# A change to a kernel

A Trainium2 kernel in raw Bass. Each change is traced through the code before it is run; then its result is given, and at the end why.

## The inputs

From the reference program:

~~~python
D_MODEL = 1024
BATCH = 1
SEQ = 1024
DEPTH = 1
CTX_LEN = 256
GRID_W = 64
D_MIX = D_MODEL
HEAD_DIM = 64
D_ATTN = D_MIX // 2
N_Q_HEADS = D_ATTN // HEAD_DIM
N_KV_HEADS = 2
Q_PER_KV = N_Q_HEADS // N_KV_HEADS
D_KV = N_KV_HEADS * HEAD_DIM
D_LRU = D_MIX - D_ATTN
LRU_BLOCKS = 8
LRU_BLOCK = D_LRU // LRU_BLOCKS
CONV_W = 4
CONV_PAD_LEFT = 2
RG_C = 8.0
ROPE_THETA = 10000.0
ROPE_FREQS = HEAD_DIM // 4
Q_BLOCK = 128
D_IN = D_ATTN + 2 * D_KV + 2 * D_LRU
PEER_HEADS = 8
PEER_NKEYS = 128
PEER_N = PEER_NKEYS * PEER_NKEYS
PEER_DKEY = 256
PEER_TOPK = 16
PEER_CHUNK = 128
N_MOD = 6
EPS = 1e-6
kernel_name = "hybrid_rglru_gqa_peer_prefix_dit"
_drawn_inputs = setup_inputs
def setup_inputs(seed: int = 0) -> dict:
    key = jax.random.key(seed)
    ks = jax.random.split(key, 26)
    f32 = jnp.float32
    def nrm(k, shape, scale):
        return jax.random.normal(k, shape, f32) * scale
    def gain(k, n):
        return 1.0 + 0.02 * jax.random.normal(k, (DEPTH, n), f32)
    a0 = jax.random.uniform(ks[25], (DEPTH, 2, D_LRU), f32, 0.9, 0.999)
    rg_lambda = jnp.log(a0) - jnp.log1p(-a0)
    return {
        "x": nrm(ks[0], (BATCH, SEQ, D_MODEL), 1.0),
        "c": nrm(ks[1], (BATCH, D_MODEL), 1.0),
        "ctx": nrm(ks[2], (BATCH, CTX_LEN, D_MODEL), 1.0),
        "c_ctx": nrm(ks[3], (D_MODEL,), 1.0),
        "w_mod": nrm(ks[4], (DEPTH, D_MODEL, N_MOD * D_MODEL), 0.5 * D_MODEL ** -0.5),
        "b_mod": nrm(ks[5], (DEPTH, N_MOD * D_MODEL), 0.01),
        "g_pre_mix": gain(ks[6], D_MODEL),
        "g_post_mix": gain(ks[7], D_MODEL),
        "g_pre_ffn": gain(ks[8], D_MODEL),
        "g_post_ffn": gain(ks[9], D_MODEL),
        "w_in": nrm(ks[10], (DEPTH, D_MODEL, D_IN), D_MODEL ** -0.5),
        "q_norm_g": gain(ks[11], HEAD_DIM),
        "k_norm_g": gain(ks[12], HEAD_DIM),
        "conv_w": nrm(ks[13], (DEPTH, CONV_W, D_LRU), CONV_W ** -0.5),
        "conv_b": nrm(ks[14], (DEPTH, D_LRU), 0.01),
        "rg_wa": nrm(ks[15], (DEPTH, 2, LRU_BLOCKS, LRU_BLOCK, LRU_BLOCK), LRU_BLOCK ** -0.5),
        "rg_ba": nrm(ks[16], (DEPTH, 2, D_LRU), 0.01),
        "rg_wi": nrm(ks[17], (DEPTH, 2, LRU_BLOCKS, LRU_BLOCK, LRU_BLOCK), LRU_BLOCK ** -0.5),
        "rg_bi": nrm(ks[18], (DEPTH, 2, D_LRU), 0.01),
        "rg_lambda": rg_lambda,
        "w_out": nrm(ks[19], (DEPTH, D_MIX, D_MODEL), D_MIX ** -0.5),
        "peer_wq": nrm(ks[20], (DEPTH, D_MODEL, PEER_HEADS * PEER_DKEY), D_MODEL ** -0.5),
        "peer_subkeys": nrm(ks[21], (DEPTH, PEER_HEADS, 2, PEER_NKEYS, PEER_DKEY // 2), (PEER_DKEY // 2) ** -0.5),
        "peer_u": nrm(ks[22], (DEPTH, PEER_N, D_MODEL), D_MODEL ** -0.5),
        "peer_v": nrm(ks[23], (DEPTH, PEER_N, D_MODEL), D_MODEL ** -0.5),
    }
def setup_inputs(seed=0):
    import zlib
    import numpy as np
    out = dict(_drawn_inputs(seed))
    spreads = {}
    factors = {'g_post_ffn': 8.0, 'q_norm_g': 8.0, 'k_norm_g': 8.0, 'rg_ba': 8.0, 'rg_bi': 6.926}
    for name, (base, spread) in spreads.items():
        noise = np.random.default_rng([zlib.crc32(name.encode()), seed]).standard_normal(out[name].shape)
        drawn = base * np.exp(spread * noise) if base else spread * noise
        out[name] = __import__('jax').numpy.asarray(drawn.astype(out[name].dtype))
    for name, factor in factors.items():
        out[name] = (out[name] * factor).astype(out[name].dtype)
    return out
~~~

## The kernel

This version passes the check below. Parts that the changes do not touch are left out, as marked.

~~~python
from contextlib import ExitStack
import numpy as np
import concourse.bass as bass
from concourse import mybir
ALU = mybir.AluOpType
ACT = mybir.ActivationFunctionType
AX = mybir.AxisListType.X
F32 = mybir.dt.float32
U32 = mybir.dt.uint32
P = 128
D = 1024
KT = D // P
SEQ, CTX = 1024, 256
GRID_W = 64
NX, NC_ = SEQ // P, CTX // P
NTOK = NX + NC_
HD = 64
NQ, NKV = 8, 2
D_ATTN = NQ * HD
D_KV = NKV * HD
D_LRU = 512
LF = D_LRU // P
# ... lines 23 to 25 left out
GAP = 3
XLW = PADL + CTX + GAP + SEQ + 1
LW = CTX + GAP + SEQ
RG_C = 8.0
# ... lines 30 to 35 stand in the diff
QUADS, QP = 4, 32
# ... lines 37 to 42 left out
LEAD, TAIL = 60, 4
RUN = 4
# ... lines 45 to 50 left out
COLS_AHEAD = 8
# ... lines 52 to 54 left out
class Chain:
    def __init__(self, eng, sem):
        self.eng, self.sem, self.k = eng, sem, 0
    def step(self, ins):
        self.k += 1
        return ins.then_inc(self.sem, 1)
    def sync(self):
        self.eng.wait_ge(self.sem, self.k)
    def link(self, ins):
        self.step(ins)
        self.sync()
# ... lines 66 to 68 left out
def layer(nc, t):
    with ExitStack() as ctx:
        def sb(name, shape, dt=F32):
            return ctx.enter_context(nc.sbuf_tensor(name, shape, dt))
        def sem(name):
            return ctx.enter_context(nc.semaphore(name))
        ident = sb("ident", [P, P])
        wbig = sb("wbig", [P, KT * 2048])
        KVL, ZQ = KT * (2 * D_KV + D_LRU), KT * 512
# ... lines 78 to 80 left out
        bd = wbig[:, KVL + 2 * ZQ:KVL + 2 * ZQ + 16 * P].rearrange("p (j n) -> p j n", j=16)
        wq = wbig[:, :].rearrange("p (t n) -> p t n", t=KT)
        skT = sb("skT", [P, 2 * PH, NK])
        kT = sb("kT", [P, NKV, KEYS])
        v = sb("v", [P, NTOK, D_KV])
        rows = sb("rows", [P, D])
        G1, A2, B2, G2 = (32 * i for i in range(4))
        one_a2 = sb("one_a2", [P, 1])
# ... lines 89 to 94 left out
        lrub = sb("lrub", [P, 2, 2, LF])
        lam = sb("lam", [P, 2, LF])
        lt = sb("lt", [P, 5, 2 * LF])
        lruk = sb("lruk", [P, 2 * LF])
        ARENA = 28752
        arena = sb("arena", [P, ARENA])
        at = [0]
        def view(n, *dims):
            assert at[0] + n <= ARENA, at[0] + n
            a = arena[:, at[0]:at[0] + n]
            at[0] += n
            if dims:
                names = "abcd"[:len(dims)]
                a = a.rearrange("p (%s) -> p %s" % (" ".join(names), " ".join(names)),
                                **dict(zip(names, dims)))
            return a
        XL = view(LF * XLW, LF, XLW)
        Z = view(LF * SEQ, LF, SEQ)
        lru_at = at[0]
        xp = view(2 * D, 2, D)
# ... lines 115 to 138 stand in the diff
        def hf(f):
            return cu0 if f % 2 else hf0
        at[0] = 0
        wm_lo = view(4 * 2048, 4, 2048)
# ... lines 143 to 152 stand in the diff
        at[0] = ATT_AT
        acc = view(8 * 512, 8, 512)
        at[0] = ATT_AT
        pr = view(KEYS)
        pT = view(KEYS, NTOK, P)
        qc = view(4 * P, 4, P)
        lc = view(4 * P, 4, P)
        att = view(4 * P, 4, P)
        at[0] = 0
# ... lines 162 to 167 left out
        sel = view(SELS * QP, SELS, QP)
        hot = view(2 * QP)
        wT = view(P)
        idxf = view(P)
# ... lines 172 to 180 stand in the diff
        oneh = mix.rearrange("p (h k a) -> p h k a", h=4, k=TOPK)
        ixu = sb("ixu", [P, PH, 2, TOPK], U32)
        posu = sb("posu", [P, PH, TOPK], U32)
        idx_new = sb("idx_new", [P, SLOTS], U32)
# ... lines 185 to 187 left out
        psum = ctx.enter_context(nc.psum_tensor("psum", [P, 8 * 512], F32))
        def bank(b, n=1):
            return psum[:, 512 * b:512 * (b + n)]
# ... lines 191 to 198 left out
        def similar(u, i):
            return bank(2 * u + i // 4)[:, (i % 4) * NK:(i % 4 + 1) * NK]
# ... lines 201 to 214 left out
        q_scr = nc.dram_tensor("q_scr", (NX, P, 4 * P), F32, kind="Internal").ap()
        l_scr = nc.dram_tensor("l_scr", (LF, P, SEQ), F32, kind="Internal").ap()
        S = {n: sem(n) for n in (
            "consts_made", "vec_chain", "act_chain", "pool_chain", "c_loaded", "bmod_loaded", "gcol_loaded",
            "gains_loaded", "wm_loaded0", "wm_loaded1", "wm_loaded2", "wm_loaded3", "wm_used", "sub_loaded",
            "rows_ready", "acc_zeroed", "acc_loaded", "staged_in0", "staged_in1", "mod_summed", "mod_rows", "mod_out",
            "silu_ready", "tanh_c", "g1_ready", "a2_ready", "b2_ready", "g2_ready",
            "modT_ready", "row_out", "modc_ready", "kvl_loaded", "w_q_loaded", "w_z_loaded", "x_loaded", "x_sq",
# ... lines 223 to 238 left out
        def wait(eng, name, val):
            if isinstance(val, int) and val <= 0:
                return
            eng.wait_ge(S[name], val)
        @block.sync
        def _(sp):
            for i, name in enumerate(("c", "c_ctx")):
                sp.dma_start(ccol[:, i, :], t[name].rearrange("(p t) -> p t", p=P)).then_inc(S["c_loaded"], 16)
            sp.dma_start(bmod[0:1, :], t["b_mod"][:, 0:2 * D]).then_inc(S["bmod_loaded"], 16)
            wmv = t["w_mod"].rearrange("(p t) n -> p t n", p=P)
            for i in range(4):
                dst = (wm_lo, wm_hi)[i // 2][:, 2 * (i % 2):2 * (i % 2) + 2, :]
# ... lines 251 to 256 stand in the diff
            sp.dma_start(cosr, t["cos"]).then_inc(S["tab_loaded"], 16)
            sp.dma_start(sinr, t["sin"]).then_inc(S["tab_loaded"], 16)
            for i, name in enumerate(("q_norm_g", "k_norm_g")):
                sp.dma_start(gq[:, i, :], t[name].broadcast_to([P, HD])).then_inc(S["tab_loaded"], 16)
# ... lines 261 to 265 left out
            sp.dma_start(w_q, w_inv[:, :, 0:D_ATTN]).then_inc(S["w_q_loaded"], 16)
# ... lines 267 to 275 stand in the diff
            sp.wait_ge(S["bd_zeroed"], 1)
            for d in range(2):
                for g, w in enumerate(("rg_wa", "rg_wi")):
                    for b in range(2):
# ... lines 280 to 286 stand in the diff
            load_x_pair(2)
            store_q(0)
            load_x_pair(3)
# ... lines 290 to 308 stand in the diff
            sp.dma_start(wq[:, KT - 1, :], wqv[:, KT - 1, :]).then_inc(S["wq_last"], 16)
            sp.wait_ge(S["lru_i"], 2 * LF)
            sp.dma_start(wo, t["w_out"].rearrange("(t p) n -> p t n", p=P)).then_inc(S["wo_loaded"], 16)
            store_l(LF - 1)
            def load_front(n):
                sp.wait_ge(S["scores_ready"], NQ * n)
                sp.dma_start(qc, q_scr[bass.ds(n, 1)].rearrange("o p (j c) -> (o p) j c", j=4))\
                    .then_inc(S["q_loaded"], 16)
# ... lines 317 to 319 left out
            def load_x(n):
                wait(sp, "xm_moved", n)
# ... lines 322 to 343 left out
            sp.wait_ge(S["out_stored"], 16 * NX)
            sp.wait_ge(S["q_stored"], 16 * NX)
        @block.gpsimd
        def _(pool):
# ... lines 348 to 351 left out
            nc.gpsimd.memset(sil32, 0.0)
# ... lines 353 to 360 stand in the diff
            pool.wait_ge(S["wm_used"], 1)
            for lo, hi in ((0, PADL), (PADL + CTX, PADL + CTX + GAP), (XLW - 1, XLW)):
# ... lines 363 to 369 stand in the diff
                pool.dma_start(staged[:, i % 2], wml[:, t0:t0 + 2, 512 * (n + 4):512 * (n + 4) + 512])\
# ... lines 371 to 383 left out
            pool.sem_inc(S["mod_summed"], 1)
# ... lines 385 to 388 left out
            pool.wait_ge(S["q_stored"], 16 * NX)
            ch.link(nc.gpsimd.memset(hot, 0.0))
            nc.gpsimd.memset(hot[:, QP - 1:QP], 1.0).then_inc(S["hot_made"], 1)
# ... lines 392 to 457 left out
        def _(act):
# ... lines 459 to 461 left out
            A(csil, ccol, ACT.Tanh, scale=0.5).then_inc(S["tanh_c"], 1)
            def x_norm(m):
                act.wait_ge(S["x_loaded"], 16 * m + 16)
                ch.link(A(junk, xp[:, 0, :], ACT.Square, accum_out=small[:, 0:1]))
                A(junk, xp[:, 1, :], ACT.Square, accum_out=small[:, 1:2]).then_inc(S["x_sq"], 1)
                act.wait_ge(S["x_var"], m + 1)
                A(small[:, 2:4], small[:, 2:4], ACT.Sqrt).then_inc(S["x_sd"], 1)
            def x_mod(m, latent):
# ... lines 470 to 476 stand in the diff
                lo = 0 if latent else D_ATTN
                for tt in range(2):
                    n = 2 * m + tt
                    act.wait_ge(S["qkv_ready"], n + 1)
                    wait(act, "rot_ready", n)
# ... lines 482 to 487 stand in the diff
                                act.wait_ge(S["lru_ready"], LF * m + f + 1)
                                dst = XL[:, f, bass.ds(m * 256 + (PADL + GAP), 256)] if latent \
                                    else XL[:, f, PADL:PADL + CTX]
                            else:
# ... lines 492 to 497 stand in the diff
                        A(qst, bank(4), ACT.Copy).then_inc(S["q_staged"], 1)
                    if tt == 0 and more:
                        x_norm(m + 1)
                    if tt == 0 and m > 1:
# ... lines 502 to 506 left out
            def z_square(m):
                wait(act, "z_done", m - 1)
                act.wait_ge(S["lz_out"], LF + 2 * LF * m)
                A(zt, Z[:, :, 256 * m - 256:256 * m], ACT.Square, scale=GELU_C ** 0.5).then_inc(S["z_sq"], 1)
# ... lines 511 to 516 stand in the diff
            x_mod(0, False)
            pair(0, False, True)
            act.wait_ge(S["lam_abs"], 1)
# ... lines 520 to 554 stand in the diff
                wait(act, "pt_ready", n * ATT_T + 3 * h)
                A(pr, psum[:, score_at(n):score_at(n) + KEYS], ACT.Exp, scale=HD ** -0.5, bias=small[:, a:a + 1],
                  accum_out=small[:, b:b + 1]).then_inc(S["probs_ready"], 1)
            def attention(n, early, cols):
                probs(n, 0)
                for h in range(NQ):
# ... lines 561 to 569 left out
                    act.wait_ge(S["pv_ready"], n * NQ + h + 1)
# ... lines 571 to 573 left out
            def post(n, cols):
                cols(OUT_AT + 6)
                act.wait_ge(S["out_half"], 2 * n + 2)
                A(sq, psum[:, 0:D], ACT.Square, accum_out=small[:, 48:49]).then_inc(S["mix_sq"], 1)
                A(mix, psum[:, 0:D], ACT.Copy)
                act.wait_ge(S["mix_var"], n + 1)
                A(small[:, 49:50], small[:, 49:50], ACT.Sqrt).then_inc(S["mix_sd"], 1)
# ... lines 581 to 629 left out
            def square_sum(c, s_done):
                act.wait_ge(S["s_ready"], s_done)
                act.wait_ge(S["ffn_out"], c + 1)
                A(sq, ff, ACT.Square, accum_out=small[:, 52:53]).then_inc(S["ffn_sq"], 1)
            def root(c):
                act.wait_ge(S["ffn_var"], c + 1)
                A(small[:, 53:54], small[:, 53:54], ACT.Sqrt).then_inc(S["ffn_sd"], 1)
            def gelu(c):
                act.wait_ge(S["gelu_in"], c + 1)
                A(gx, gx, ACT.Tanh, scale=GELU_K).then_inc(S["gelu_tanh"], 1)
# ... lines 640 to 650 left out
            def move_pT(h, g):
                l, k = 3 * h + g, 4 if g < 2 else 2
                act.wait_ge(S["pt_ready"], l + 1)
                A(pT[:, 4 * g:4 * g + k, :], bank(6 + l % 2)[:, 0:k * P], ACT.Copy).then_inc(S["pt_out"], 1)
            def move_pv(h):
# ... lines 656 to 688 stand in the diff
            attention(1, True, none)
# ... lines 690 to 695 left out
            for k in range(NX - 2):
                made = [LEAD]
                def cols(b):
                    hi = min(LEAD + b // RUN * RUN + COLS_AHEAD, SLOTS)
# ... lines 700 to 714 left out
        def _(dve):
# ... lines 716 to 723 left out
            def x_norm(m):
# ... lines 725 to 730 left out
                ch.step(V.tensor_scalar(xp[:, 0, :], xp[:, 0, :], small[:, 4:5], None, ALU.mult))
                V.tensor_scalar(xp[:, 1, :], xp[:, 1, :], small[:, 5:6], None, ALU.mult)\
                    .then_inc(S["xn_ready"], 1)
            def x_mod(m, latent):
# ... lines 735 to 741 stand in the diff
                h0 = 0 if latent else NQ
                lo = h0 * HD
                for tt in range(2):
# ... lines 745 to 760 left out
                    wait(dve, "qkT_ready", n)
# ... lines 762 to 782 left out
                    for dup in range(2):
                        ch.step(V.tensor_tensor(
                            rot[:, 512:768].rearrange("p (k u d) -> p k u d", k=2, u=2)[:, :, dup, :],
                            qk[:, 512:640].rearrange("p (k d) -> p k d", k=2),
# ... lines 787 to 792 stand in the diff
                    if tt == 0 and more:
                        x_norm(m + 1)
                    elif tt == 0:
                        dve.wait_ge(S["xl_padded"], 1)
                        dve.wait_ge(S["xT_ready"], NTOK // 2)
                        for f in range(2):
                            dve.wait_ge(S["lz_out"], 1 + f + LF + 2 * LF * (NTOK // 2 - 2))
# ... lines 800 to 805 stand in the diff
# ... lines 806 to 810 left out
            def z_gelu(m):
                zm = Z[:, :, 256 * m - 256:256 * m]
# ... lines 813 to 818 stand in the diff
                for j in range(1, CONV_W):
                    ch.link(V.scalar_tensor_tensor(cu(f), XL[:, f, j:j + LW], convw[:, f, j:j + 1], cu(f),
                                                   ALU.mult, ALU.add))
                dve.sem_inc(S["conv_done"], 1)
# ... lines 823 to 825 left out
            dve.wait_ge(S["modT_ready"], 1)
            dve.wait_ge(S["gcol_loaded"], 16)
            cols = bank(6).rearrange("p (j g q) -> p q g j", j=4, g=4)
            for i in range(2):
                scale, shift = (modc[:, 2 * i + o, :].rearrange("p (g j) -> p g j", g=2) for o in range(2))
# ... lines 831 to 864 left out
            ch.link(V.scalar_tensor_tensor(lt[:, 4, :], lt[:, 3, :], 2.0, lt[:, 4, :], ALU.mult, ALU.add))
            ch.link(V.tensor_scalar(lruk[:, :], lt[:, 4, :], -RG_C / 2, None, ALU.mult))
            dve.sem_inc(S["lruk_ready"], 1)
# ... lines 868 to 885 stand in the diff
                    if f == 2:
                        dve.wait_ge(S["lru_stored0"], 16)
                    elif f == 3:
# ... lines 889 to 894 stand in the diff
                                                 hb[:, 0:1], ALU.mult, ALU.add))
                dve.sem_inc(S["lru_free"], 1)
# ... lines 897 to 908 left out
            def negmax(n, h):
                a = 44 + h % 2
                dve.wait_ge(S["scores_ready"], n * NQ + h + 1)
# ... lines 912 to 914 left out
            def normalise(n, h):
                b = 46 + h % 2
                dve.wait_ge(S["probs_ready"], n * NQ + h + 1)
# ... lines 918 to 929 left out
            def variance(count, at_, sq, var):
                dve.wait_ge(S[sq], count)
                V.tensor_scalar(small[:, at_ + 1:at_ + 2], small[:, at_:at_ + 1], 1.0 / D, EPS,
                                ALU.mult, ALU.add).then_inc(S[var], 1)
# ... lines 934 to 936 left out
            def top16(lists):
                passed = S["top_passed"]
                def each(op, alone=True):
                    for vals, idx, src, scratch in lists:
                        ch.step(op(vals, idx, src, scratch))
                    if alone:
                        ch.sync()
                        dve.sem_inc(passed, 1)
                each(lambda vals, idx, src, scratch: V.max(vals[:, 0:8], src))
                each(lambda vals, idx, src, scratch: V.max_index(idx[:, 0:8], vals[:, 0:8], src), alone=False)
                each(lambda vals, idx, src, scratch: V.match_replace(scratch, vals[:, 0:8], src, NEG))
                each(lambda vals, idx, src, scratch: V.max(vals[:, 8:16], scratch))
                each(lambda vals, idx, src, scratch: V.max_index(idx[:, 8:16], vals[:, 8:16], scratch))
# ... lines 950 to 982 stand in the diff
                    ch.link(V.tensor_reduce(selv[:, p_], oneh, AX, ALU.add))
                wait(dve, "idx_taken", 2 * n - 1 + u)
# ... lines 985 to 1041 left out
            def turn_indices(n):
                dve.wait_ge(S["idxT_ready"], n + 1)
                wait(dve, "idxT_taken", n)
# ... lines 1045 to 1047 left out
            def filler(c):
                done = [0]
                def fill(upto):
                    hi = min(upto, SLOTS)
                    u_slots(c, done[0], hi)
                    done[0] = max(done[0], hi)
# ... lines 1054 to 1064 stand in the diff
                a = 2 * f
# ... lines 1066 to 1120 left out
        def _(pe):
            M = nc.tensor.matmul
            T = nc.tensor.transpose
            pe.wait_ge(S["consts_made"], 2)
            def x_transpose(m):
                pe.wait_ge(S["xn_ready"], m + 1)
                for tt in range(2):
                    for kt in range(KT):
# ... lines 1129 to 1135 stand in the diff
                    n = 2 * m + tt
                    toks = slice(tt * P, tt * P + P)
                    wait(pe, "k_staged", n)
                    if latent:
                        if tt:
                            pe.wait_ge(S["q_staged"], n - 2)
# ... lines 1142 to 1153 stand in the diff
                            if latent:
                                pe.wait_ge(S["lz_out"], out_before + l - 1)
                            else:
                                wait(pe, "lz_out", l - 1)
                            w, o = (w_z, f * P) if tt else (w_kvl, 2 * D_KV + f * P)
                            for kt in range(KT):
# ... lines 1160 to 1165 stand in the diff
                            T(bank(4)[:, j * P:(j + 1) * P], rot[:, j * P:(j + 1) * P], ident[:, :])
# ... lines 1167 to 1190 left out
            ins.then_inc(S["modT_ready"], 1)
# ... lines 1192 to 1194 left out
            pe.wait_ge(S["w_q_loaded"], 16)
# ... lines 1196 to 1222 stand in the diff
                    pe.wait_ge(S["probs_normed"], h + 1)
                    if h == 0:
                        pe.wait_ge(S["mod_out"], 1)
                else:
                    wait(pe, "att_ready", h)
                wait(pe, "pt_out", l - 1)
                for j in range(4 if g < 2 else 2):
                    kt = 4 * g + j
                    ins = T(bank(6 + l % 2)[:, j * P:(j + 1) * P], pr[:, kt * P:(kt + 1) * P], ident[:, :])
                ins.then_inc(S["pt_ready"], 1)
# ... lines 1233 to 1238 left out
            def scores(n, h):
                if h == 0:
                    pe.wait_ge(S["q_loaded"], 16 * n + 16)
                    wait(pe, "idxT_copied", n)
                wait(pe, "probs_ready", n * NQ + h)
                o, at_ = 64 * (h % 2), score_at(n)
# ... lines 1245 to 1368 left out
            def turn_weights(c):
                wait(pe, "ffn_out", c)
# ... lines 1371 to 1375 left out
            def v_slots(c, lo, hi):
                for j in range(lo, hi):
# ... lines 1378 to 1380 left out
                    for b in range(2):
                        ins = M(bank(4 + b)[QP * q:QP * q + QP, :], lhsT=sel[:, j % SELS, :],
                                rhs=ring[:, r, 512 * b:512 * b + 512], start=(i == 0), stop=(i == QP - 1))
# ... lines 1384 to 1406 stand in the diff
            post(0, none)
# ... lines 1408 to 1414 left out
            for k in range(NX - 2):
                done = [LEAD]
                def fill(b):
                    hi = min(LEAD + b // RUN * RUN, SLOTS)
# ... lines 1419 to 1438 left out
def _rope_tables():
# ... lines 1440 to 1442 left out
    pos = np.arange(SEQ)
# ... lines 1444 to 1479 left out
~~~

## The check

Each version is built for the chip and then run in the instruction-level simulator with its race detector on. The run must end, and the outputs must be finite and agree with the reference within bounds. A version can fail by a data race, a semaphore race, a deadlock, NaN or inf, wrong values, a read of memory that it has not written, or a refusal by the build. The simulator fills memory that was never written with NaN and refuses most reads of bytes that still belong to an earlier tile.

## Change 1, to the kernel above

~~~diff
--- before.py
+++ after.py
@@ -30,6 +30,9 @@
 KEYS = CTX + SEQ
 PH, NK, DK = 8, 128, 128
 TOPK = 16
+WIDE, NARROW = 4, 4
+FULL = WIDE * TOPK
+PAIRS = FULL + (TOPK - WIDE) * NARROW
 SLOTS = PH * TOPK
 HALF_SLOTS = SLOTS // 2
 RING = 8
@@ -115,24 +118,26 @@
         hT = view(KT * 2 * P, KT, 2 * P)
         cosr = view(NTOK * HD, NTOK, HD)
         sinr = view(NTOK * HD, NTOK, HD)
+        junk = view(D)
+        at[0] = max(at[0], lru_at + 5 * LW + 1)
         tabs = view(4 * NTOK * HD, 4, NTOK, HD)
         gq = view(2 * HD, 2, HD)
         early_at = at[0]
         qk = view(640)
         rot = view(768)
         swp = view(640)
-        junk = view(D)
-        stage_at = at[0]
         staged = view(4 * 512, 2, 2, 512)
         qst = view(4 * P)
+        early_end = at[0]
         at[0] = lru_at
         cu0 = view(LW)
-        tr, ti, av, bv = (view(2 * LW, 2, LW) for _ in range(4))
+        tr, ti, av, bv = zip(*([view(LW) for _ in range(4)] for _ in range(2)))
         hf0 = view(LW)
         hb = view(LW)
-        assert at[0] >= stage_at + 4 * 512 + 4 * P
+        assert at[0] >= early_end
         ones = view(P)
         csil = view(2 * KT, 2, KT)
+        zt_at = at[0]
         zt = view(SEQ, LF, 2 * P)
         def cu(f):
             return cu0 if f == 0 else XL[:, f - 1, 0:LW]
@@ -143,10 +148,13 @@
         wm_hi = wbig[:, KVL:KVL + 4 * 2048].rearrange("p (t n) -> p t n", t=4)
         at[0] = early_at
         bmod = view(2 * D)
-        at[0] = stage_at
+        at[0] = zt_at
         rowm = view(512)
         ccol = view(2 * KT, 2, KT)
         sil32 = view(KT * QP, KT, QP)
+        hT_last = skT[:, :, :].rearrange("p a b -> p (a b)").rearrange("p (t n) -> p t n", t=KT)
+        def tokens(m):
+            return hT_last if m == NTOK // 2 - 1 else hT
         def wm(kt):
             return (wm_lo, wm_hi)[kt // 4][:, kt % 4, :]
         ATT_AT = ARENA - 4096
@@ -172,9 +180,11 @@
         ff = hxT.rearrange("p t n -> p (t n)")
         act_, gx, wt, gate, top = (view(SLOTS) for _ in range(5))
         cand = view(TOPK * TOPK)
-        cnd2 = view(TOPK * TOPK)
-        tv = view(2 * TOPK, 2, TOPK)
+        cnd2 = view(4 * NK, 4, NK)
+        tv = view(4 * TOPK, 2, 2, TOPK)
+        pairs = cand[:, 0:2 * PAIRS].rearrange("p (h n) -> p h n", h=2)
         pabu = cand[:, 0:P].bitcast(U32).rearrange("p (a h k) -> p a h k", a=2, h=4)
+        pab = cand[:, 0:P].rearrange("p (a h k) -> p a h k", a=2, h=4)
         selv = cand[:, P:2 * P].rearrange("p (a h k) -> p a h k", a=2, h=4)
         q_tok = pr[:, 0:D]
         q_T = pT[:, 0:8, :]
@@ -251,6 +261,9 @@
                 sp.dma_start(dst, wmv[:, 2 * i:2 * i + 2, 0:2 * D]).then_inc(S["wm_loaded%d" % i], 16)
                 if i == 0:
                     sp.dma_start(xp, t["xin"][0:2].rearrange("t p d -> p t d")).then_inc(S["x_loaded"], 16)
+            sp.wait_ge(S["acc_zeroed"], 1)
+            sp.dma_start(acc[0:1, :, :], t["b_mod"][:, 2 * D:6 * D].rearrange("o (i n) -> o i n", i=8))\
+                .then_inc(S["acc_loaded"], 16)
             sp.dma_start(gcol[:, :], t["g_pre_mix"]).then_inc(S["gcol_loaded"], 16)
             w_inv = t["w_in"].rearrange("(t p) n -> p t n", p=P)
             sp.dma_start(w_kvl, w_inv[:, :, D_ATTN:QKV + D_LRU]).then_inc(S["kvl_loaded"], 16)
@@ -267,9 +280,6 @@
             sp.dma_start(w_z, w_inv[:, :, QKV + D_LRU:D_IN]).then_inc(S["w_z_loaded"], 16)
             for dst, name in ((lrub, "lru_bias"), (lam, "rg_lambda"), (convw, "conv_w"), (convb, "conv_b")):
                 sp.dma_start(dst[:], t[name]).then_inc(S["lruw_loaded"], 16)
-            sp.wait_ge(S["acc_zeroed"], 1)
-            sp.dma_start(acc[0:1, :, :], t["b_mod"][:, 2 * D:6 * D].rearrange("o (i n) -> o i n", i=8))\
-                .then_inc(S["acc_loaded"], 16)
             sp.wait_ge(S["rows_ready"], 1)
             for g, name in ((G1, "g_post_mix"), (A2, "g_pre_ffn"), (G2, "g_post_ffn")):
                 sp.dma_start(rows[g:g + 1, :], t[name]).then_inc(S["gains_loaded"], 16)
@@ -280,7 +290,6 @@
                         j = (2 * d + g) * LF
                         sp.dma_start(bd[64 * b:64 * b + 64, j:j + LF, 64 * b:64 * b + 64],
                                      t[w][d, b::2].rearrange("f i j -> i f j")).then_inc(S["bd_loaded"], 16)
-            sp.dma_start(skT[:], t["subkeys"]).then_inc(S["sub_loaded"], 16)
             def store_q(x):
                 sp.wait_ge(S["q_staged"], x + 1)
                 sp.dma_start(q_scr[x], qst).then_inc(S["q_stored"], 16)
@@ -290,19 +299,22 @@
             store_q(1)
             store_q(2)
             load_x_pair(4)
-            for x in range(3, NX):
+            for x in range(3, NX - 2):
+                store_q(x)
+            sp.wait_ge(S["mod_rows"], 1)
+            sp.wait_ge(S["q_stored"], 16)
+            sp.dma_start(qc, q_scr[0].rearrange("p (j c) -> p j c", j=4)).then_inc(S["q_loaded"], 16)
+            for x in range(NX - 2, NX):
                 store_q(x)
             def store_l(f):
                 sp.wait_ge(S["lru_out"], f + 1)
                 sp.dma_start(l_scr[f], hf(f)[:, CTX + GAP:LW]).then_inc(S["lru_stored%d" % (f % 2)], 16)
-            sp.wait_ge(S["mod_rows"], 1)
-            sp.wait_ge(S["q_stored"], 16 * NX)
-            sp.dma_start(qc, q_scr[0].rearrange("p (j c) -> p j c", j=4)).then_inc(S["q_loaded"], 16)
             wqv = t["wq"].rearrange("(t p) n -> p t n", p=P)
             sp.wait_ge(S["qkv_ready"], NTOK)
             sp.wait_ge(S["lru_ready"], LF * NTOK // 2)
             sp.wait_ge(S["z_ready"], LF * NX // 2)
             sp.dma_start(wq[:, 0:KT - 1, :], wqv[:, 0:KT - 1, :]).then_inc(S["wq_loaded"], 16)
+            sp.dma_start(skT[:], t["subkeys"]).then_inc(S["sub_loaded"], 16)
             for f in range(LF - 1):
                 store_l(f)
             sp.wait_ge(S["gates_i"], 2 * LF)
@@ -353,8 +365,8 @@
             nc.gpsimd.memset(ones, 1.0).then_inc(S["consts_made"], 1)
             nc.gpsimd.iota(iota16[:, :], pattern=[[1, TOPK]], base=0, channel_multiplier=0,
                            allow_small_or_imprecise_dtypes=True).then_inc(S["consts_made"], 1)
+            nc.gpsimd.memset(acc, 0.0).then_inc(S["acc_zeroed"], 1)
             nc.gpsimd.memset(bd, 0.0).then_inc(S["bd_zeroed"], 1)
-            nc.gpsimd.memset(acc, 0.0).then_inc(S["acc_zeroed"], 1)
             ch.link(nc.gpsimd.memset(one_a2[:, :], 0.0))
             ch.link(nc.gpsimd.memset(one_a2[A2:A2 + 1, :], 1.0))
             nc.gpsimd.memset(rows[:, :], 1.0).then_inc(S["rows_ready"], 1)
@@ -363,7 +375,6 @@
                 ins = nc.gpsimd.memset(XL[:, :, lo:hi], 0.0)
             ins.then_inc(S["xl_padded"], 1)
             wml = t["w_mod"].rearrange("(p t) n -> p t n", p=P)
-            pool.wait_ge(S["modT_ready"], 1)
             pool.wait_ge(S["acc_loaded"], 16)
             def stage(i):
                 n, t0 = i // 4, 2 * (i % 4)
@@ -470,7 +481,7 @@
                 sc_, sh_ = (0, 1) if latent else (2, 3)
                 act.wait_ge(S["xT_ready"], m + 1)
                 for kt in range(KT):
-                    ins = A(hT[:, kt, P:2 * P], psum[:, D + kt * P:D + (kt + 1) * P], ACT.Identity,
+                    ins = A(tokens(m)[:, kt, P:2 * P], psum[:, D + kt * P:D + (kt + 1) * P], ACT.Identity,
                             scale=modc[:, sc_, kt:kt + 1], bias=modc[:, sh_, kt:kt + 1])
                 ins.then_inc(S["hT_act"], 1)
             def pair(m, latent, more):
@@ -482,6 +493,9 @@
                     A(swp[:, lo:640], psum[:, 2048 + lo:2048 + 640], ACT.Square).then_inc(S["qk_sq"], 1)
                     act.wait_ge(S["qk_var"], n + 1)
                     A(small[:, 16 + lo // HD:26], small[:, 16 + lo // HD:26], ACT.Sqrt).then_inc(S["qk_sd"], 1)
+                    if tt and not more:
+                        act.wait_ge(S["lruk_ready"], 1)
+                        gate_r(0)
                     if tt == 0 or latent:
                         for f in range(LF):
                             if tt == 0:
@@ -492,6 +506,9 @@
                                 act.wait_ge(S["z_ready"], LF * m - LF + f + 1)
                                 dst = Z[:, f, bass.ds(m * 256 - 256, 256)]
                             A(dst, bank(6 + f % 2)[:, 0:256], ACT.Copy).then_inc(S["lz_out"], 1)
+                            if tt and not more and f == 1:
+                                gate_a(0)
+                                gate_i(0)
                     if latent:
                         act.wait_ge(S["qkT_ready"], n + 1)
                         wait(act, "q_stored", 16 * (n - 2))
@@ -511,6 +528,26 @@
             def z_tanh(m):
                 act.wait_ge(S["z_in"], m)
                 A(zt, zt, ACT.Tanh, scale=GELU_K).then_inc(S["z_tanh"], 1)
+            def kcol(k):
+                return lruk[:, LF * (k % 2) + k // 2:LF * (k % 2) + k // 2 + 1]
+            def gate_r(k):
+                d = k % 2
+                act.wait_ge(S["gates_r"], k + 1)
+                wait(act, "lru_m", k - 1)
+                A(tr[d], psum[:, 0:LW], ACT.Tanh, scale=0.5, bias=lrub[:, d, 0, k // 2:k // 2 + 1])\
+                    .then_inc(S["r_out"], 1)
+            def gate_a(k):
+                d = k % 2
+                wait(act, "lru_free", k - 1)
+                act.wait_ge(S["r_out"], k + 1)
+                ch.link(A(av[d], tr[d], ACT.Exp, scale=kcol(k), bias=kcol(k)))
+                A(bv[d], av[d], ACT.Square)
+                A(tr[d], tr[d], ACT.Tanh, scale=kcol(k), bias=kcol(k)).then_inc(S["lru_a"], 1)
+            def gate_i(k):
+                d = k % 2
+                act.wait_ge(S["gates_i"], k + 1)
+                A(ti[d], psum[:, 0:LW], ACT.Tanh, scale=0.5, bias=lrub[:, d, 1, k // 2:k // 2 + 1])\
+                    .then_inc(S["i_out"], 1)
             x_norm(0)
             act.wait_ge(S["modc_ready"], 1)
             act.wait_ge(S["wm_used"], 1)
@@ -520,35 +557,14 @@
             A(lt[:, 1, :], lt[:, 0, :], ACT.Exp, scale=-1.0).then_inc(S["lam_exp"], 1)
             for m in range(1, NTOK // 2):
                 pair(m, True, m + 1 < NTOK // 2)
-            act.wait_ge(S["lruk_ready"], 1)
-            act.wait_ge(S["z_ready"], LF * NX // 2)
-            def kcol(k):
-                return lruk[:, LF * (k % 2) + k // 2:LF * (k % 2) + k // 2 + 1]
-            def gate_r(k):
-                d = k % 2
-                act.wait_ge(S["gates_r"], k + 1)
-                wait(act, "lru_m", k - 1)
-                A(tr[:, d], psum[:, 0:LW], ACT.Tanh, scale=0.5, bias=lrub[:, d, 0, k // 2:k // 2 + 1])\
-                    .then_inc(S["r_out"], 1)
-            def gate_a(k):
-                d = k % 2
-                wait(act, "lru_free", k - 1)
-                act.wait_ge(S["r_out"], k + 1)
-                ch.link(A(av[:, d], tr[:, d], ACT.Exp, scale=kcol(k), bias=kcol(k)))
-                A(bv[:, d], av[:, d], ACT.Square)
-                A(tr[:, d], tr[:, d], ACT.Tanh, scale=kcol(k), bias=kcol(k)).then_inc(S["lru_a"], 1)
-            def gate_i(k):
-                d = k % 2
-                act.wait_ge(S["gates_i"], k + 1)
-                A(ti[:, d], psum[:, 0:LW], ACT.Tanh, scale=0.5, bias=lrub[:, d, 1, k // 2:k // 2 + 1])\
-                    .then_inc(S["i_out"], 1)
-            def lru_roots(f):
+            def lru_clamp(f):
                 for d in range(2):
                     act.wait_ge(S["lru_m"], 2 * f + d + 1)
-                    ch.step(A(bv[:, d], bv[:, d], ACT.Relu, scale=-1.0))
+                    ch.step(A(bv[d], bv[d], ACT.Relu, scale=-1.0))
+            def lru_roots():
                 ch.sync()
                 for d in range(2):
-                    A(bv[:, d], bv[:, d], ACT.Sqrt, scale=0.25).then_inc(S["lru_s"], 1)
+                    A(bv[d], bv[d], ACT.Sqrt, scale=0.25).then_inc(S["lru_s"], 1)
             def probs(n, h):
                 a, b = 44 + h % 2, 46 + h % 2
                 act.wait_ge(S["negmax_ready"], n * NQ + h + 1)
@@ -656,33 +672,42 @@
                 o = 64 * (h % 2)
                 act.wait_ge(S["pv_ready"], h + 1)
                 A(att[o:o + 64, h // 2, :], first_pv(h), ACT.Copy).then_inc(S["att_ready"], 1)
-            gate_r(0)
+            act.wait_ge(S["rot_ready"], NTOK)
+            gate_r(1)
+            z_tanh(NX // 2)
             act.wait_ge(S["qkT_ready"], NTOK)
             act.wait_ge(S["mod_out"], 1)
-            gate_a(0)
-            gate_i(0)
-            gate_r(1)
-            z_tanh(NX // 2)
-            probs(0, 0)
             gate_a(1)
             gate_i(1)
-            for f in range(LF):
-                lru_roots(f)
-                for s in (2 * f, 2 * f + 1):
-                    if f + 1 < LF:
-                        gate_r(s + 2)
-                        if s % 2:
-                            gate_a(s + 2)
-                    move_pT(s, 0)
-                    move_pT(s, 1)
-                    if f + 1 < LF:
-                        if s % 2 == 0:
-                            gate_a(s + 2)
-                        gate_i(s + 2)
-                    move_pT(s, 2)
-                    if s + 1 < NQ:
-                        probs(0, s + 1)
-                    move_pv(s)
+            probs(0, 0)
+            for f in range(LF - 1):
+                a = 2 * f
+                lru_clamp(f)
+                if f:
+                    move_pv(a - 1)
+                lru_roots()
+                gate_r(a + 2)
+                for g in range(3):
+                    move_pT(a, g)
+                gate_a(a + 2)
+                gate_i(a + 2)
+                probs(0, a + 1)
+                gate_r(a + 3)
+                move_pv(a)
+                gate_a(a + 3)
+                for g in range(3):
+                    move_pT(a + 1, g)
+                gate_i(a + 3)
+                probs(0, a + 2)
+            lru_clamp(LF - 1)
+            move_pv(NQ - 3)
+            lru_roots()
+            for h in (NQ - 2, NQ - 1):
+                for g in range(3):
+                    move_pT(h, g)
+                if h + 1 < NQ:
+                    probs(0, h + 1)
+                move_pv(h)
             act.wait_ge(S["lru_out"], LF)
             post(0, none)
             gates(0)
@@ -735,7 +760,7 @@
                 sc_, sh_ = (0, 1) if latent else (2, 3)
                 dve.wait_ge(S["xT_first"], m + 1)
                 for kt in range(KT):
-                    ins = V.tensor_scalar(hT[:, kt, 0:P], psum[:, kt * P:(kt + 1) * P],
+                    ins = V.tensor_scalar(tokens(m)[:, kt, 0:P], psum[:, kt * P:(kt + 1) * P],
                                           modc[:, sc_, kt:kt + 1], modc[:, sh_, kt:kt + 1], ALU.mult, ALU.add)
                 ins.then_inc(S["hT_vec"], 1)
             def pair(m, latent, more):
@@ -787,6 +812,8 @@
                             swp[:, 512:640].rearrange("p (k d) -> p k d", k=2), ALU.add))
                     ch.sync()
                     dve.sem_inc(S["rot_ready"], 1)
+                    if tt and not more:
+                        lru_in(0)
                     dve.wait_ge(S["qkT_ready"], n + 1)
                     V.tensor_copy(kT[:, :, bass.ds(n * P, P)],
                                   bank(5)[:, 0:2 * P].rearrange("p (k n) -> p k n", k=2)).then_inc(S["k_staged"], 1)
@@ -800,6 +827,11 @@
                             conv(f)
                     if tt == 0 and m > 1:
                         z_gelu(m - 1)
+                    if tt == 0 and not more:
+                        dve.wait_ge(S["mod_rows"], 1)
+                        dve.wait_ge(S["gains_loaded"], 48)
+                        V.scalar_tensor_tensor(rows[:, :], bank(2, 2), one_a2[:, 0:1], rows[:, :],
+                                               ALU.add, ALU.mult).then_inc(S["mod_out"], 1)
                 if more:
                     x_mod(m + 1, True)
                 if latent:
@@ -813,6 +845,12 @@
                 dve.wait_ge(S["z_tanh"], m)
                 ch.link(V.scalar_tensor_tensor(zm, zt, 1.0, zm, ALU.add, ALU.mult))
                 dve.sem_inc(S["z_done"], 1)
+            def lru_in(k):
+                f, d = k // 2, k % 2
+                dve.wait_ge(S["lru_a"], k + 1)
+                V.scalar_tensor_tensor(bv[d], bv[d], 1.0, tr[d], ALU.add, ALU.mult).then_inc(S["lru_m"], 1)
+                dve.wait_ge(S["i_out"], k + 1)
+                V.scalar_tensor_tensor(ti[d], ti[d], 1.0, cu(f), ALU.add, ALU.mult).then_inc(S["lru_i"], 1)
             def conv(f):
                 ch.link(V.tensor_scalar(cu(f), XL[:, f, 0:LW], convw[:, f, 0:1], convb[:, f:f + 1],
                                         ALU.mult, ALU.add))
@@ -868,18 +906,12 @@
             for m in range(1, NTOK // 2):
                 pair(m, True, m + 1 < NTOK // 2)
             lx = slice(CTX + GAP, LW)
-            def lru_in(k):
-                f, d = k // 2, k % 2
-                dve.wait_ge(S["lru_a"], k + 1)
-                V.scalar_tensor_tensor(bv[:, d], bv[:, d], 1.0, tr[:, d], ALU.add, ALU.mult).then_inc(S["lru_m"], 1)
-                dve.wait_ge(S["i_out"], k + 1)
-                V.scalar_tensor_tensor(ti[:, d], ti[:, d], 1.0, cu(f), ALU.add, ALU.mult).then_inc(S["lru_i"], 1)
             def lru_scan(s):
                 f, d = s // 2, s % 2
-                a_, b_ = av[:, d], bv[:, d]
+                a_, b_ = av[d], bv[d]
                 dve.wait_ge(S["lru_s"], s + 1)
                 dve.wait_ge(S["lru_i"], s + 1)
-                ch.link(V.tensor_tensor(b_, b_, ti[:, d], ALU.mult))
+                ch.link(V.tensor_tensor(b_, b_, ti[d], ALU.mult))
                 if d == 0:
                     ch.step(V.memset(a_[:, CTX:CTX + GAP], 1.0))
                     ch.link(V.memset(b_[:, CTX:CTX + GAP], 0.0))
@@ -889,6 +921,8 @@
                         dve.wait_ge(S["lru_stored1"], 16)
                     ch.link(V.tensor_tensor_scan(hf(f), a_, b_, 0.0, ALU.mult, ALU.add))
                 else:
+                    if s == 1:
+                        dve.wait_ge(S["q_stored"], 16 * NX)
                     ch.link(V.tensor_tensor_scan(hb[:, 0:CTX][:, ::-1], a_[:, 0:CTX][:, ::-1],
                                                  b_[:, 0:CTX][:, ::-1], 0.0, ALU.mult, ALU.add))
                     ch.link(V.tensor_tensor_scan(hb[:, lx][:, ::-1], a_[:, lx][:, ::-1], b_[:, lx][:, ::-1],
@@ -950,33 +984,43 @@
             def retrieve(n, u, between):
                 if n:
                     dve.wait_ge(S["s_ready"], 2 * n + u + 1)
-                for j in range(4):
-                    if n == 0 and j == 0:
-                        dve.wait_ge(S["s_first"], u + 1)
-                    if n == 0 and j == 2:
-                        dve.wait_ge(S["s_ready"], u + 1)
+                for j in range(2):
+                    if n == 0:
+                        dve.wait_ge(S["s_ready" if j else "s_first"], u + 1)
                     dve.sem_inc(S["top_passed"], 1)
-                    h = 4 * u + j
-                    top16([(tv[:, p_, :], ixu[:, h, p_, :], similar(u, 2 * j + p_), cnd2[:, p_ * NK:(p_ + 1) * NK])
-                           for p_ in range(2)])
-                    if j == 3:
+                    h = 4 * u + 2 * j
+                    top16([(tv[:, i, p_, :], ixu[:, h + i, p_, :], similar(u, 4 * j + 2 * i + p_),
+                            cnd2[:, 2 * i + p_, :]) for i in range(2) for p_ in range(2)])
+                    if j == 1:
                         dve.sem_inc(S["s_used"], 1)
-                    ch.link(V.tensor_tensor(cand.rearrange("p (a b) -> p a b", a=TOPK),
-                                            tv[:, 0, :].unsqueeze(2).broadcast_to([P, TOPK, TOPK]),
-                                            tv[:, 1, :].unsqueeze(1).broadcast_to([P, TOPK, TOPK]), ALU.add))
+                    for lo, hi, at_, k in ((0, WIDE, 0, TOPK), (WIDE, TOPK, FULL, NARROW)):
+                        size = [P, 2, hi - lo, k]
+                        ch.step(V.tensor_tensor(
+                            pairs[:, :, at_:at_ + (hi - lo) * k].rearrange("p h (a b) -> p h a b", b=k),
+                            tv[:, :, 0, lo:hi].unsqueeze(3).broadcast_to(size),
+                            tv[:, :, 1, 0:k].unsqueeze(2).broadcast_to(size), ALU.add))
+                    ch.sync()
                     dve.sem_inc(S["top_passed"], 1)
-                    top16([(top[:, TOPK * h:TOPK * h + TOPK], posu[:, h, :], cand, cnd2)])
-                    if j == 1:
+                    top16([(top[:, TOPK * (h + i):TOPK * (h + i + 1)], posu[:, h + i, :], pairs[:, i, :],
+                            cnd2[:, i, 0:PAIRS]) for i in range(2)])
+                    if j == 0:
                         between()
                 hs = slice(4 * u, 4 * u + 4)
-                ch.step(V.tensor_scalar(pabu[:, 0], posu[:, hs, :], 4, None, ALU.logical_shift_right))
-                ch.link(V.tensor_scalar(pabu[:, 1], posu[:, hs, :], 15, None, ALU.bitwise_and))
+                pos, low = posu[:, hs, :], selv.bitcast(U32)
+                ch.step(V.tensor_scalar(pabu[:, 0], pos, 4, None, ALU.logical_shift_right))
+                ch.step(V.tensor_scalar(pabu[:, 1], pos, 2, None, ALU.logical_shift_right))
+                ch.step(V.tensor_scalar(low[:, 0], pos, 12, None, ALU.bitwise_and))
+                ch.link(V.tensor_scalar(low[:, 1], pos, 3, None, ALU.bitwise_and))
+                ch.step(V.scalar_tensor_tensor(pab[:, 0], pabu[:, 1], float(3 * WIDE), pabu[:, 0],
+                                               ALU.subtract, ALU.max))
+                ch.link(V.scalar_tensor_tensor(selv[:, 0], pos, float(FULL), low[:, 0], ALU.is_lt, ALU.mult))
+                ch.link(V.tensor_tensor(pab[:, 1], selv[:, 0], low[:, 1], ALU.add))
                 if u == 0:
                     dve.wait_ge(S["s_ready"], 2 * n + 2)
                 for p_ in range(2):
                     ch.link(V.tensor_tensor(
                         oneh.rearrange("p h k a -> p (h k) a"),
-                        pabu[:, p_].rearrange("p h k -> p (h k)").unsqueeze(2).broadcast_to([P, 4 * TOPK, TOPK]),
+                        pab[:, p_].rearrange("p h k -> p (h k)").unsqueeze(2).broadcast_to([P, 4 * TOPK, TOPK]),
                         iota16[:, :].unsqueeze(1).broadcast_to([P, 4 * TOPK, TOPK]), ALU.is_equal))
                     ch.link(V.tensor_tensor(oneh, oneh, ixu[:, hs, p_, :].unsqueeze(2)
                                             .broadcast_to([P, 4, TOPK, TOPK]), ALU.mult))
@@ -1054,11 +1098,6 @@
                 return fill
             def none(j):
                 pass
-            dve.wait_ge(S["mod_rows"], 1)
-            dve.wait_ge(S["gains_loaded"], 48)
-            V.scalar_tensor_tensor(rows[:, :], bank(6, 2), one_a2[:, 0:1], rows[:, :], ALU.add, ALU.mult)\
-                .then_inc(S["mod_out"], 1)
-            lru_in(0)
             negmax(0, 0)
             lru_in(1)
             for f in range(LF):
@@ -1129,7 +1168,28 @@
                         ins = T(psum[:, tt * D + kt * P:tt * D + (kt + 1) * P], xp[:, tt, kt * P:(kt + 1) * P],
                                 ident[:, :])
                     ins.then_inc(S["xT_ready" if tt else "xT_first"], 1)
+            def gate(k, g):
+                f, d = k // 2, k % 2
+                if g == 0 and d == 0:
+                    pe.wait_ge(S["conv_done"], f + 1)
+                if g:
+                    pe.wait_ge(S["r_out"], k + 1)
+                else:
+                    wait(pe, "i_out", k)
+                for o in range(0, LW, 512):
+                    w = min(512, LW - o)
+                    ins = M(psum[:, o:o + w], lhsT=bd[:, (2 * d + g) * LF + f, :], rhs=cu(f)[:, o:o + w],
+                            start=True, stop=True)
+                ins.then_inc(S["gates_i" if g else "gates_r"], 1)
+            def mod_sum():
+                pe.wait_ge(S["mod_summed"], 1)
+                for i in range(2):
+                    for g, b in ((G1, 0), (B2, 2), (A2, 4), (G2, 6)):
+                        ins = M(bank(2 + i)[g:g + QP, :], lhsT=ones[:, 0:QP], rhs=acc[:, b + i, :],
+                                start=True, stop=True)
+                ins.then_inc(S["mod_rows"], 1)
             def pair(m, latent, more):
+                hT = tokens(m)
                 pe.wait_ge(S["hT_vec"], m + 1)
                 out_before = LF + 2 * LF * (m - 1)
                 for tt in range(2):
@@ -1142,12 +1202,18 @@
                         for kt in range(KT):
                             M(bank(4), lhsT=hT[:, kt, toks], rhs=w_q[:, kt, :],
                               start=(kt == 0), stop=(kt == KT - 1))
+                    if tt and not more:
+                        mod_sum()
                     for kt in range(KT):
                         ins = M(bank(5)[:, 0:256], lhsT=hT[:, kt, toks], rhs=w_kvl[:, kt, 0:2 * D_KV],
                                 start=(kt == 0), stop=(kt == KT - 1))
                     ins.then_inc(S["qkv_ready"], 1)
                     if tt == 0:
                         pe.wait_ge(S["hT_act"], m + 1)
+                    if tt and not more:
+                        pe.wait_ge(S["mod_out"], 1)
+                        pe.wait_ge(S["bd_loaded"], 16 * 8)
+                        gate(0, 0)
                     if tt == 0 or latent:
                         for f in range(LF):
                             l = LF * tt + f
@@ -1160,6 +1226,8 @@
                                 ins = M(bank(6 + f % 2)[:, 0:256], lhsT=w[:, kt, o:o + P], rhs=hT[:, kt, :],
                                         start=(kt == 0), stop=(kt == KT - 1))
                             ins.then_inc(S["z_ready" if tt else "lru_ready"], 1)
+                            if tt and not more and f == 1:
+                                gate(0, 1)
                     pe.wait_ge(S["rot_ready"], n + 1)
                     if latent:
                         for j in range(4):
@@ -1196,27 +1264,6 @@
             pe.wait_ge(S["w_z_loaded"], 16)
             for m in range(1, NTOK // 2):
                 pair(m, True, m + 1 < NTOK // 2)
-            def gate(k, g):
-                f, d = k // 2, k % 2
-                if g == 0 and d == 0:
-                    pe.wait_ge(S["conv_done"], f + 1)
-                if g:
-                    pe.wait_ge(S["r_out"], k + 1)
-                else:
-                    wait(pe, "i_out", k)
-                for o in range(0, LW, 512):
-                    w = min(512, LW - o)
-                    ins = M(psum[:, o:o + w], lhsT=bd[:, (2 * d + g) * LF + f, :], rhs=cu(f)[:, o:o + w],
-                            start=True, stop=True)
-                ins.then_inc(S["gates_i" if g else "gates_r"], 1)
-            def mod_sum():
-                pe.wait_ge(S["mod_summed"], 1)
-                pe.wait_ge(S["lz_out"], LF + 2 * LF * (NTOK // 2 - 1))
-                for i in range(2):
-                    for g, b in ((G1, 0), (B2, 2), (A2, 4), (G2, 6)):
-                        ins = M(bank(6 + i)[g:g + QP, :], lhsT=ones[:, 0:QP], rhs=acc[:, b + i, :],
-                                start=True, stop=True)
-                ins.then_inc(S["mod_rows"], 1)
             def turn_probs(h, g):
                 l = 3 * h + g
                 if g == 0:
@@ -1384,23 +1431,20 @@
                     ins.then_inc(S["v_used"], 1)
             def none(b):
                 pass
-            gate(0, 0)
-            mod_sum()
-            gate(0, 1)
+            gate(1, 0)
             pe.wait_ge(S["k_staged"], NTOK)
             pe.wait_ge(S["q_staged"], NX)
-            gate(1, 0)
             scores(0, 0)
             gate(1, 1)
+            pe.wait_ge(S["lz_out"], LF + 2 * LF * (NTOK // 2 - 1))
             gate(2, 0)
             for s in range(2 * LF):
                 if s + 1 < 2 * LF:
                     scores(0, s + 1)
-                turn_probs(s, 0)
-                turn_probs(s, 1)
+                for g in range(3):
+                    turn_probs(s, g)
                 if s + 2 < 2 * LF:
                     gate(s + 2, 1)
-                turn_probs(s, 2)
                 values(s)
                 if s + 3 < 2 * LF:
                     gate(s + 3, 0)
~~~

### Trace

1. The hunks in order.
 - Constants: WIDE = NARROW = 4, FULL = 64, PAIRS = 64 + 12*4 = 112.
 - Arena: `junk` moves before `tabs`; `tr/ti/av/bv` become eight separate views; `rowm/ccol/sil32` move under `zt`; `hT_last` lies in `skT`.
 - Later views: `cnd2` grows 256 to 512, `tv` 32 to 64; `pairs` and `pab` are new names over `cand`.
 - SP: `acc` load earlier, `skT` load later, `qc` load before the last two q stores.
 - Pool: `acc` zeroed before `bd`; the `modT_ready` wait goes.
 - ACT, DVE, PE: `gate(0,*)`, `lru_in(0)` and `mod_sum` move into the last pair, the sum now in banks 2 and 3; ACT's attention/LRU interleave is reordered.
 - `retrieve`: two heads at a time, pruned candidate grid, new decode.

2. Arena addresses in words. LF*XLW = 4*1286 = 5144 (conv needs 3 + 1283 columns, so PADL = 2). Z ends at 9240 = `lru_at`. xp ends 11288, hT 13336, cosr 13976, sinr 14616, junk 15640. The max gives 9240 + 6415 + 1 = 15656. tabs ends 18216, gq 18344, qk 18984, rot 19752, swp 20392, staged 22440, qst 22952. The LRU side: cu0 ends 10523, tr0 11806, ti0 13089, av0 14372, bv0 15655, tr1 16938, ti1 18221, av1 19504, bv1 20787, hf0 22070, hb 23353. The assertion 23353 >= 22952 holds. ones and csil end at 23497; zt ends at 24521, below ATT_AT = 24656. rowm + ccol + sil32 = 784, inside zt's 1024.

3. Does set 0 destroy something live when `gate_r(0)` runs inside pair 4? tr0 covers xp and hT. PE reads `tokens(4)` = skT in that pair, and `gates_r` is raised after pair 3's matmuls and all x transposes; the Trainium skill states that matmuls complete in program order. bv0 covers junk, whose last write belongs to `x_norm(4)` in pair 3, passed through `x_sq` and `x_var`. av0 and bv0 cover cosr and sinr; the lines that turn them into tabs are left out, as are the rope reads. The printed layout keeps tabs above 15655. Nothing printed reads cosr late.

4. Set 1: tr1 overlies tabs, and `act.wait_ge(S["rot_ready"], NTOK)` precedes `gate_r(1)`. av1 and bv1 overlie qk, rot, swp and staged; `qkT_ready` NTOK and `mod_out` precede `gate_a(1)`. Pool's sums precede `mod_summed`, hence `mod_out`. hb overlies qst, closed by the DVE wait `q_stored` 128 at s == 1.

5. With `modT_ready` gone, what does Pool's first DMA into staged (20392..22440) hit? bmod is 18344..20392 and touches but does not overlap it; rowm, ccol and sil32 are at 23497 and above. Closed. `acc_zeroed` now comes before the bd memset, and SP waits for it before gcol; no printed Pool wait lies before it.

6. skT as hT_last: 16*128 = 2048 = 8*256. The subkey DMA follows `qkv_ready` 10, `lru_ready` 20 and `z_ready` 16, the last PE readers. The consumer's wait on `sub_loaded` is left out.

7. PSUM in pair 4. `mod_sum` writes banks 2 and 3, four distinct quadrants, each `start=True`. Their previous reader is ACT's x_mod, and PE waited `hT_act` 5 at tt = 0. DVE reads `bank(2, 2)` and raises `mod_out`. PE waits `mod_out` before `gate(0,0)`, which writes columns 0..1282, banks 0 to 2; DVE's reads of banks 0 and 1 closed at `hT_vec` 5. The f loop uses banks 6 and 7.

8. Deadlock in pair 4? PE at n = 9 needs `k_staged` 9 and `q_staged` 7. ACT staged x = 6 after `q_stored` 96, stores 0..5, all issued by SP before `mod_rows`. PE sums. DVE, waiting at the end of tt = 0 behind conv(0), conv(1) and z_gelu(3), gets `mod_rows` and gives `mod_out`. `gate(0,0)` runs, then ACT's `gate_r(0)`. PE f = 0, 1 need `lz_out` 31, 32, already given at tt = 0. `gate(0,1)` needs `r_out` 1. ACT copies f = 0 and 1, then gate_a(0) and gate_i(0). PE f = 2 needs 33. DVE's `lru_in(0)` stands after `rot_ready` 10, so PE's transposes do not wait for it. No cycle.

9. `sp.wait_ge(S["q_stored"], 16)` with several stores on one semaphore: can partial completions meet it? ACT waits `q_stored` 16*x before staging x, so store 5 is issued only after 80 has arrived. One store is in flight at a time. The qc bytes lie in acc, whose PE readers finished at `mod_rows`.

10. After the pairs: PE `gate(1,0)` needs `i_out` 1; `k_staged` 10 follows lru_in(0); `q_staged` 8 needs store 6, issued after `mod_rows`. ACT reaches probs(0,0) after gate_i(1), whose gate PE issues after scores(0,0). Trip f = 0: gate_r(2) takes the gate issued before the loop; the three moves of head 0 feed PE's turns; gate_a(2) needs scan 0; gate_i(2) follows PE's gate(2,1). gate_r(3) needs gate(3,0), after values(0), which `pt_out` 3 permits. move_pv(0) then lets turn_probs(1,1) pass `att_ready` 1. Head 1's moves come before gate_i(3), as PE has its turns before gate(3,1).

11. Middle trip f = 1: lru_clamp waits for lru_in(2) and (3), whose ACT inputs are done; move_pv(1) comes before head 2's moves, so pT is not overwritten under values(1). Last: clamp(3), move_pv(5), then heads 6 and 7. DVE's loop body is left out; no ACT input required by lru_m is behind the clamp.

12. Candidate set: a pair (a,b) in the top 16 has (a+1)(b+1) <= 16. For a >= 4 that gives b <= 2, covered by NARROW = 4. Two heads use 224 of cand's 256. `similar(u, 4j+2i+p_)` reaches 7; j = 1 begins at index 4, the second bank, after `s_ready`. The operands have three free dims, within the three 3-D patterns of tensor_tensor.

13. Decode. pos = 63: max(15-12, 3) = 3, b = 12+3 = 15. pos = 52: max(1, 3) = 3, b = 4. pos = 64: max(4, 4) = 4, b = 0. pos = 111: max(27-12, 6) = 15, b = 3. All right. Each float output replaces the u32 operand at identical addresses, element by element; `pab[:, 1]` is written only after the link that ends the read of `pabu[:, 1]`. Values are below 2^24, so the fp32 conversion named by the Trainium skill's VectorE page is exact. The final passes of top16 sync before cand is reused.

14. Does the `top_passed` count still suit any waiters? Per half it was 4*(1+4+1+4) = 40; it is now 2*10 = 20. No printed line waits on it. A fixed threshold of the old total would hang; nothing printed shows one. The 288 words of growth in the later view cannot be totalled, since neighbouring views are left out.

15. No fault follows from the printed lines. The riskiest new access is set 0 and gate(0,0) inside the live last pair, closed by `tokens(m)` using skT and by `pe.wait_ge(S["mod_out"], 1)`. The remaining doubt is the halved `top_passed` count, which would show as a hang. The forecast is a pass.

Verdict before the run: it passes the check (chance of passing: 70 in 100).

### Result

The version passed the check.

## Why change 1 passed

A near version failed with a data race:

~~~text
RaceCondition: Single-core race (core 0)
WRITE(arena) without proper synchronization with prior op READ(arena) that updates q_stored to 128, but this WRITE only waited on q_stored >= 112. The prior op is SDMA packets on HWDGE queue of SP (qSPDynamicHW) engines 0,1,2,3,4,5,6,7,8,9,10,11,12,13,14,15 (#44 on engine 0).
Prior Instruction I-114 :  SP DMACopy wait:S[q_staged]>=8 out=[dt.float32@q_scr_set+458752:[[512, 128], [1, 512]]] in=[dt.float32@arena_set+22440:[[28752, 128], [1, 512]]] queue=qSPDynamicHW mode=Copy oob_is_err=True cce_op=AluOpType.bypass single_packet=False ant_dge_precooked=True  update:S[q_stored]+=16
[cut]
~~~

From that version to this one:

~~~diff
--- before.py
+++ after.py
@@ -922,4 +922,6 @@
                     ch.link(V.tensor_tensor_scan(hf(f), a_, b_, 0.0, ALU.mult, ALU.add))
                 else:
+                    if s == 1:
+                        dve.wait_ge(S["q_stored"], 16 * NX)
                     ch.link(V.tensor_tensor_scan(hb[:, 0:CTX][:, ::-1], a_[:, 0:CTX][:, ::-1],
                                                  b_[:, 0:CTX][:, ::-1], 0.0, ALU.mult, ALU.add))
~~~

The easiest place to break is the overlap of `qst` and `hb`. By the printed `view` sizes `qst` spans words 22440 to 22952 and `hb` 22070 to 23353. The message for the near version names SP's read at 22440 by the store of `q_scr_set+458752`, the eighth q block. It does not name the write. Likely it is the second backward scan, since `hb[:, lx]` starts at 22329, while `hb[:, 0:CTX]` ends at 22326. The 112 likely comes from ACT's `wait(act, "q_stored", 16 * (n - 2))` at n = 9.

The previous kernel had the same kind of overlap. There `sp.wait_ge(S["q_stored"], 16 * NX)` stood before the `qc` load, so `q_loaded`, `scores(0, 0)` and `negmax(0, 0)` carried all eight stores to DVE. This change loads `qc` after `q_stored` 16 and thereby cuts that chain. `dve.wait_ge(S["q_stored"], 16 * NX)` at `s == 1` restores it directly, before either backward scan.

The rule comes from the message: a compute write over bytes that a DMA reads must be ordered after that DMA, here by its completion count. The Trainium skill's DMA page agrees: only the full increment shows that a transfer is finished.

On a chip. No chip run of this version is shown, and a pass in the simulator leaves that open.

The trace in hindsight. The forecast was right. Step 4 decided it, naming `hb` over `qst` and the DVE wait for 128; the near run shows that without this wait the checker finds a race. Step 15 ranks set 0 inside the last pair as riskiest, but no run tests that ranking.

The recounts of the arena ends, the `lz_out` values 31 to 33, the 112 pairs, the decode samples and the `top_passed` totals 40 and 20 agree with the code.

Steps 3, 6, 10, 11 and 14 rested partly on left-out lines: the rope reads, the `sub_loaded` consumer, the attention helpers, the DVE loop body and the neighbouring views. In the simulator the pass settles these doubts, and the unsummed later views fit the build.

To carry over. When a change weakens or moves a DMA-count wait, such as the `q_stored` wait before the `qc` load, list every later write that relied on it through other engines, and check that each buffer laid over the DMA's source still waits for the full count.
